# A change to a kernel

A Trainium2 kernel in raw Bass. Each change is traced through the code before it is run; then its result is given, and at the end why.

## The inputs

From the reference program:

~~~python
D_MODEL = 1024
BATCH = 1
SEQ = 1024
DEPTH = 1
SSM_WIDTH = D_MODEL // 2
SSM_GROUP = 16
SSM_GROUPS = SSM_WIDTH // SSM_GROUP
SSM_STATE = 64
N_HEADS = 8
HEAD_DIM = 64
ATTN_WIDTH = N_HEADS * HEAD_DIM
KV_DIM = HEAD_DIM
IDX_HEADS = 4
IDX_DIM = 64
INDEX_TOPK = 256
Q_BLOCK = 128
N_BRANCH = 2
D_FF = -(-8 * D_MODEL // (3 * 256)) * 256
RMS_EPS = 1e-6
DT_MIN = 1e-3
DT_MAX = 1e-1
IN_SIZES = (SSM_WIDTH, ATTN_WIDTH, KV_DIM, KV_DIM, IDX_HEADS * IDX_DIM, IDX_DIM, IDX_HEADS, N_BRANCH * D_MODEL)
IN_COLS = sum(IN_SIZES)
IN_SPLITS = tuple(int(s) for s in np.cumsum(IN_SIZES)[:-1])
DEPTH_2 = 2
SSD_HEAD_DIM = 64
SSD_WIDTH = D_MODEL
SSD_HEADS = SSD_WIDTH // SSD_HEAD_DIM
SSD_GROUPS = 4
SSD_STATE = 128
SSD_CONV = 4
SSD_CHUNK = 128
SSD_CONV_CH = SSD_WIDTH + 2 * SSD_GROUPS * SSD_STATE
DA_QK_DIM = 64
DA_V_DIM = 128
DA_HEADS = D_MODEL // DA_V_DIM
DA_QK_WIDTH = DA_HEADS * 2 * DA_QK_DIM
DA_WIDTH = DA_HEADS * DA_V_DIM
REL_BUCKETS = 32
REL_MAX_DIST = 128
def setup_inputs(seed=0):
    out = dict(first_inputs(seed))
    for name, value in second_inputs(seed + 1).items():
        if name != "x":
            out[name + "_2"] = value
    return out
def setup_inputs(seed=0):
    import zlib
    import numpy as np
    out = dict(_drawn_inputs(seed))
    spreads = {}
    factors = {'norm1_g': 3.127,
     'A_re': 8.0,
     'B_re': 3.105,
     'B_im': 3.172,
     'C_re': 3.15,
     'C_im': 3.205,
     'b_glu': 8.0,
     'q_norm_g': 8.0,
     'k_norm_g': 8.0,
     'idx_k_norm_g': 6.019}
    for name, (base, spread) in spreads.items():
        noise = np.random.default_rng([zlib.crc32(name.encode()), seed]).standard_normal(out[name].shape)
        drawn = base * np.exp(spread * noise) if base else spread * noise
        out[name] = __import__('jax').numpy.asarray(drawn.astype(out[name].dtype))
    for name, factor in factors.items():
        out[name] = (out[name] * factor).astype(out[name].dtype)
    return out
~~~

## The kernel

This version passes the check below. Parts that the changes do not touch are left out, as marked.

~~~python
from contextlib import ExitStack
import numpy as np
import concourse.bass as bass
from concourse import mybir
from concourse.alu_op_type import AluOpType as ALU
F32 = mybir.dt.float32
F32R = mybir.dt.float32r
U32 = mybir.dt.uint32
ACT = mybir.ActivationFunctionType
AX = mybir.AxisListType
P = 128
L = 1024
D = 1024
TT = L // P
KD = D // P
NC = 512
EPS = 1e-6
DMA = 16
# ... lines 19 to 43 left out
    def sb(self, name, shape, dt=F32, side="left"):
        return self.ctx.enter_context(self.nc.sbuf_tensor(f"{self.tag}_{name}", shape, dt, side=side))
    def ps(self, name, shape, dt=F32):
        return self.ctx.enter_context(self.nc.psum_tensor(f"{self.tag}_{name}", shape, dt))
    def sem(self, name):
        sem = self.ctx.enter_context(self.nc.semaphore(f"{self.tag}_{name}"))
        self.numbers.append(sem.num)
        return sem
# ... lines 52 to 55 left out
        self.eng, self.sem, self.base, self.n = eng, sem, 0, 0
# ... lines 57 to 64 left out
    def turn(self, r, per):
        self.start, self.per = self.base + self.n, per
        self.base, self.n = self.start + r * per, 0
    def end(self, turns):
        assert self.n == self.per, (self.n, self.per)
        self.base, self.n = self.start + turns * self.per, 0
# ... lines 71 to 119 left out
    def load(self, eng, sem):
        at = 0
        for src in self.loads:
            n = src.shape[1]
            eng.dma_start(self.raw[:, :, at:at + n], src.rearrange("(k p) n -> p k n", p=P)).then_inc(sem, DMA)
            at += n
# ... lines 126 to 131 left out
        sq = pl.sb("sq", [P, D])
# ... lines 133 to 135 left out
        pT = pl.ps("pT", [P, KD, NC])
        ld = [pl.sem(f"x_loaded{t}") for t in range(TT)]
# ... lines 138 to 142 left out
        mean = pl.sem("mean_ready")
        root = pl.sem("root_ready")
# ... lines 145 to 235 left out
        self.BC = pl.sb("s_BC", [P, 4, S_J, S_CH])
        self.Bn, self.Cn = self.BC[:, 0:2, :, :], self.BC[:, 2:4, :, :]
        self.cB = late.sb("s_cB", [P, 2, S_J, S_CH], side="right")
        self.wide = late.sb("s_wide", [P, S_CP], side="right")
# ... lines 240 to 249 left out
        self.loaded = pl.sem("s_parameters_loaded")
        self.loads = 2
    def load(self, eng):
        n = 3 * S_J
        eng.dma_start(self.small[:, 0:3, :], self.src[:, 0:n].rearrange("p (a j) -> p a j", a=3)).then_inc(self.loaded, DMA)
        eng.dma_start(self.BC[:, :, :, :], self.src[:, n:].rearrange("p (a j c) -> p a j c", a=4, c=S_CH)).then_inc(self.loaded, DMA)
    def cmul(self, eng, ln, o, a, b, shape, neg=False, at0=0):
# ... lines 257 to 288 left out
        w_ld = pl.sem("w_loaded")
        rounded = pl.sem("w_rounded")
        split = pl.sem("w_split")
        out_st = [pl.sem(f"out_stored{b}") for b in range(B)]
# ... lines 293 to 306 left out
                def load(c):
                    seg, col, width = chunks[c]
                    if c >= 2:
                        sp.wait_ge(split, c - 1)
                    sp.dma_start(raw[:, :, :width], seg[0].rearrange("(k p) n -> p k n", p=P)[:, :, col:col + width]).then_inc(w_ld, DMA)
# ... lines 312 to 477 left out
    NS = 3
# ... lines 479 to 485 left out
        sq = pl.sb("sq", [P, D])
        st = pl.sb("st", [P, 4, TT])
        acc = pl.ps("acc", [P, HT, 2, NC])
        pT = acc[:, :, :, :].rearrange("p t h n -> p (t h) n")
        ld = [pl.sem(f"item_loaded{s}") for s in range(2)]
        res_ld = pl.store_sem("residual_loaded")
        g_ld = pl.sem("gain_loaded")
        rounded = pl.sem("item_rounded")
# ... lines 494 to 499 left out
        mean = pl.sem("mean_ready")
        root = pl.sem("root_ready")
        inv = pl.sem("inverse_ready")
        out_st = pl.store_sem("out_stored")
# ... lines 504 to 670 left out
                def store(t):
                    if final:
                        pool.wait_ge(scaled, t + 1)
                    else:
                        pool.wait_ge(added, t + 1)
                    pool.dma_start(out[t * P:(t + 1) * P, :], y[:, t, :]).then_inc(out_st, DMA)
# ... lines 677 to 711 left out
        w_ld = [pl.sem(f"w_loaded{s}") for s in range(2)]
        rounded = pl.sem("w_rounded")
# ... lines 714 to 717 left out
        out_st = [pl.store_sem(f"out_stored{s}") for s in range(2)]
# ... lines 719 to 766 left out
                def store(i):
                    c, g = i // G, i % G
                    pool.wait_ge(gated, i + 1)
                    pool.dma_start(hT[c * CW + (g // 2) * P:c * CW + (g // 2 + 1) * P, (g % 2) * NC:(g % 2 + 1) * NC],
                                   h[:, i % 2, :]).then_inc(out_st[i % 2], DMA)
# ... lines 772 to 791 left out
        rounded = pl.sem("operand_rounded")
# ... lines 793 to 798 left out
        out_st = [pl.sem(f"out_stored{s}") for s in range(2)]
# ... lines 800 to 869 left out
    R = WI0 + I_H - Q0
# ... lines 871 to 874 left out
        xs = pl.sb("xs", [P, 2, 8, P])
        sq = pl.sb("sq", [P, 2, NH, A_D])
# ... lines 877 to 879 left out
        pT = pl.ps("pT", [P, 2, 8, P])
        acc = pl.ps("acc", [P, B, NC])
        ld = [pl.sem(f"rows_loaded{s}") for s in range(2)]
        g_ld = pl.sem("gains_loaded")
        ones = pl.sem("ones_ready")
        squared = pl.sem("squared")
        mean = pl.sem("mean_ready")
        root = pl.sem("root_ready")
# ... lines 888 to 895 left out
        out_st = [pl.sem(f"scan_stored{b}") for b in range(B)]
# ... lines 897 to 903 left out
                def store(i):
                    n, b = i // 2, i % B
                    sp.wait_ge(moved, i + 1)
                    if i % 2 == 0:
                        sp.dma_start(kept["WT"][:, n * NC:(n + 1) * NC], stage[:, b, :]).then_inc(out_st[b], DMA)
                    else:
                        g = 8 * (n // 2) + n % 2
                        sp.dma_start(kept["K"][:, g:g + 7:2, :], stage[0:S_CH, b, :].rearrange("p (g m) -> p g m", m=P)).then_inc(out_st[b], DMA)
# ... lines 912 to 944 left out
                def move(i):
                    b = i % B
                    act.wait_ge(made, i + 1)
                    if i >= B:
                        act.wait_ge(out_st[b], i // B * DMA)
                    if i % 2 == 0:
                        act.activation(stage[:, b, :], acc[:, b, :], ACT.Copy).then_inc(moved, 1)
                    else:
                        act.activation(stage[0:S_CH, b, :], acc[0:S_CH, b, :], ACT.Copy).then_inc(moved, 1)
# ... lines 954 to 1046 left out
        score = pl.sb("score", [P, sum(width)])
# ... lines 1048 to 1070 left out
        w_ld = [pl.sem(f"w_loaded{s}") for s in range(2)]
        rounded = pl.sem("w_rounded")
# ... lines 1073 to 1075 left out
        out_st = [pl.sem(f"out_stored{b}") for b in range(B)]
# ... lines 1077 to 1084 left out
                def load(c):
                    sp.dma_start(w[:, c % 2, :, :], Wv[:, :, c * CW:(c + 1) * CW]).then_inc(w_ld[c % 2], DMA)
# ... lines 1087 to 1235 left out
def attend_and_scan(nc, tag, F, V, M, ident, yT, p1, prm, kept, ysT):
# ... lines 1237 to 1249 left out
    with Place(nc, tag) as pl:
        raw = pl.sb("raw", [P, 2, L])
        X = pl.sb("X", [P, 2, 2, L], F32R)
# ... lines 1253 to 1258 left out
        yo = pl.sb("yo", [P, L])
# ... lines 1260 to 1279 left out
        skip_w, m8, bias = F[:, 7, 0:S_W], F[:, 7, S_W:S_W + S_J], F[:, 7, S_W + S_J:S_W + S_J + 4]
# ... lines 1281 to 1293 left out
        out_st = [pl.store_sem(f"out_stored{q}") for q in range(2)]
        uc_ld, wt_ld, e_ld, cp_ld, mt_ld, w_ld, skip_ld, bias_ld, m8_ld = (
            pl.sem(n) for n in ("inputs_loaded", "in_weights_loaded", "decays_loaded", "out_weights_loaded", "kernels_loaded",
                                "mix_weights_loaded", "skip_loaded", "mix_bias_loaded", "radius_loaded"))
# ... lines 1298 to 1302 left out
        skipped = pl.sem("skip_ready")
# ... lines 1304 to 1313 left out
        gate = pl.sem("mix_gates_ready")
        gated = pl.sem("mix_gated")
        s_st = pl.sem("scan_output_stored")
        with nc.Block() as block:
# ... lines 1318 to 1390 left out
                def turn(n):
                    qb, a = n % N // 2, n % 2
                    pe.wait_ge(expd, n + 1)
                    if n:
                        pe.wait_ge(moved, n)
                    for c in range(qb + 1):
                        mm = pe.transpose(pE[:, c, :], E[:, a, c * P:(c + 1) * P], ident[:, :])
                    mm.then_inc(turned, 1)
# ... lines 1399 to 1488 left out
                def mask(n):
                    qb, a = n % N // 2, n % 2
                    wide = (qb + 1) * P
                    dve.wait_ge(dots, n + 1)
                    if n >= 3:
                        dve.wait_ge(expd, n - 2)
                    dve.tensor_tensor_reduce(S[:, n % 3, 0:wide], pS[:, a, :, :].rearrange("p a b -> p (a b)")[:, 0:wide],
                                             M[:, mask_at(qb):mask_at(qb) + wide], -A_D ** -0.5, -GONE, ALU.add, ALU.min,
                                             least[:, n % 4, :]).then_inc(masked, 1)
# ... lines 1498 to 1606 left out
            def _(act):
# ... lines 1608 to 1612 left out
                def exps(n):
                    qb, a = n % N // 2, n % 2
                    wide = (qb + 1) * P
# ... lines 1616 to 1619 left out
                def move(n):
                    q, qb, a = n // 2, n % N // 2, n % 2
                    act.wait_ge(turned, n + 1)
                    if q >= 2:
                        act.wait_ge(summed, q - 1)
                    act.activation(ET[:, q % 2, 0:qb + 1, a, :], pE[:, 0:qb + 1, :], ACT.Copy).then_inc(moved, 1)
# ... lines 1626 to 1667 left out
H2, P2, G2, N2 = 16, 64, 4, 128
X2 = H2 * P2
XB2 = X2 + G2 * N2
# ... lines 1671 to 1673 left out
BUCKETS, MAX_DIST = 32, 128
# ... lines 1675 to 1677 left out
def even_inputs(nc, tag, XT, pre, rest, Wx, cw, cb, ident, bcT, xbt, rel_bias, one_hot, skew, far, lam, lam_src):
# ... lines 1679 to 1686 left out
    with Place(nc, tag) as pl:
# ... lines 1688 to 1700 left out
        wide = t[0:BUCKETS + 1, 1, :, :]
# ... lines 1702 to 1704 left out
        pT = pl.ps("pT", [P, 2, TT, P])
        rows = pT[:, 1, :, :].rearrange("p (i k) n -> p i (k n)", i=2)
        w_ld = [pl.sem(f"w_loaded{s}") for s in range(2)]
        rounded = pl.sem("w_rounded")
# ... lines 1709 to 1711 left out
        out_st = [pl.store_sem(f"out_stored{b}") for b in range(B)]
# ... lines 1713 to 1722 left out
        hidden = pl.sem("last_row_set")
# ... lines 1724 to 1739 left out
        with nc.Block() as block:
            @block.sync
            def _(sp):
# ... lines 1743 to 1746 left out
                for k in range(CONV):
                    sp.dma_start(kw[:, k, :], cw[k, :].rearrange("(c p) -> p c", p=P),
                                 allow_slow_non_contiguous=True).then_inc(kernel_ld, DMA)
# ... lines 1750 to 1758 left out
            def _(pe):
                def turn(m):
                    pe.wait_ge(gated, m + 1)
                    if m == 1:
                        pe.wait_ge(row_mv, D_H)
                    if m >= 2:
                        pe.wait_ge(kept, m - 1)
                    for k in range(TT):
                        mm = pe.transpose(pT[:, m % 2, k, :], y[:, m % 2, k * P:(k + 1) * P], ident[:, :])
                    mm.then_inc(turned, 1)
# ... lines 1769 to 1795 left out
            def _(act):
                def gate(m):
                    act.wait_ge(conved, m + 1)
                    act.activation(y[:, m % 2, :], y[:, m % 2, :], ACT.Silu).then_inc(gated, 1)
# ... lines 1800 to 1841 left out
            def _(dve):
# ... lines 1843 to 1852 left out
                def convolve(m):
                    s = m % 2
                    dve.wait_ge(moved, 2 * m + 2)
                    if m >= 2:
                        if m - 2 < TOKEN_TILES:
                            dve.wait_ge(turned, m - 1)
                        if m - 2 >= X2 // P:
                            dve.wait_ge(f_st[s], ((m - 2 - X2 // P) // 2 + 1) * DMA)
# ... lines 1861 to 1868 left out
                dve.memset(tab[BUCKETS:BUCKETS + 1, :], -HUGE).then_inc(hidden, 1)
                dve.memset(x[:, :, 0:CONV - 1], 0.0).then_inc(padded, 1)
                dve.wait_ge(small_ld, 6 * DMA)
                dve.wait_ge(hidden, 1)
                link(dve.tensor_scalar(tab[0:BUCKETS, :], tab[0:BUCKETS, :], D_QK ** 0.5, None, ALU.mult))
                dve.tensor_copy(wide[:, :, :], tab[:, :].unsqueeze(2).to_broadcast([BUCKETS + 1, D_H, P])).then_inc(wided, 1)
                for i in range(2):
                    link(dve.tensor_tensor(lp[:, i, :], lv[:, 2 * i, :], lv[:, 2 * i + 1, :], ALU.mult))
                dve.tensor_reduce(ls[:, 0:2], lp[:, :, :], AX.X, ALU.add).then_inc(dot, 1)
# ... lines 1878 to 1883 left out
                for i in range(N):
# ... lines 1885 to 1888 left out
                    if i in parts:
                        j = place[i]
                        dve.wait_ge(rest_hi, j + 1)
                        if j < B:
                            for s in range(2):
                                dve.wait_ge(f_st[s], (CONV_TILES - X2 // P) // 2 * DMA)
# ... lines 1895 to 1899 left out
            def _(pool):
                def store_features(m):
                    pool.wait_ge(gated, m + 1)
                    pool.dma_start(bcT[(m - X2 // P) * P:(m + 1 - X2 // P) * P, :], y[:, m % 2, :]).then_inc(f_st[m % 2], DMA)
                def store_tokens(m):
                    pool.wait_ge(kept, m + 1)
                    pool.dma_start(xbt[:, m * P:(m + 1) * P].rearrange("(k p) n -> p k n", p=P),
# ... lines 1907 to 1911 left out
                for i in range(N):
# ... lines 1913 to 1930 left out
                    if i % 2 == 0 and 2 <= i <= conv_groups and i // 2 - 1 >= X2 // P:
# ... lines 1932 to 1937 left out
                for s in range(2):
                    pool.wait_ge(f_st[s], (CONV_TILES - X2 // P) // 2 * DMA)
                    pool.wait_ge(t_st[s], TOKEN_TILES // 2 * DMA)
def ssd_mixer(nc, tag, dt, xbt, bcT, z, prm, ident, yT):
    NCH = TT
    KINDS = 6
    DT, EA, DS, EL, NA, A0 = range(KINDS)
    with Place(nc, tag) as pl:
        tri = pl.sb("tri", [P, P])
        neg = pl.sb("neg", [P, P])
        ones = pl.sb("ones", [P, P])
# ... lines 1949 to 1956 stand in the diff
        chain = pl.sem("dve")
        sums = pl.sem("sums")
        a_in = pl.sem("a_ready")
        pre = pl.sem("argument_ready")
        post = pl.sem("exponentials_ready")
        v2 = [v[:, i, :, :].rearrange("p c h -> p (c h)") for i in range(3)]
        p2 = [pr[:, i, :, :].rearrange("p c h -> p (c h)") for i in range(KINDS)]
        with nc.Block() as block:
            @block.sync
            def _(sp):
# ... lines 1967 to 1975 stand in the diff
                pool.memset(neg[:, :], 0.0).then_inc(made, 1)
                pool.memset(ones[:, :], 1.0).then_inc(made, 1)
                pool.wait_ge(made, 3)
                for t, fill in ((tri, 0.0), (neg, -HUGE)):
                    pool.affine_select(out=t[:, :], in_=t[:, :], compare_op=ALU.is_ge, fill=fill, base=0,
                                       pattern=[[1, P]], channel_multiplier=-1).then_inc(made, 1)
                pool.wait_ge(made, 5)
# ... lines 1983 to 1989 stand in the diff
                dve.tensor_scalar(v2[2], v2[0], 0.0, None, ALU.max).then_inc(pre, 1)
                dve.wait_ge(post, 3)
                link(dve.tensor_tensor(p2[DT], v2[0], v2[2], ALU.add))
                link(dve.tensor_scalar(hd[:, 2, :], hd[:, 2, :], -1.0, None, ALU.mult))
                dve.tensor_tensor(pr[:, A0, :, :], pr[:, DT, :, :], hd[:, 2, :].unsqueeze(1).to_broadcast([P, NCH, H2]),
                                  ALU.mult).then_inc(a_in, 1)
                dve.wait_ge(sums, 2)
                dve.wait_ge(post, 5)
                link(dve.tensor_scalar(p2[NA], v2[0], -1.0, None, ALU.mult))
# ... lines 1999 to 2005 stand in the diff
                act.wait_ge(post, 2)
                act.activation(v2[0], v2[1], ACT.Ln, bias=1.0).then_inc(post, 1)
                act.wait_ge(sums, 2)
                act.activation(v2[0], ps0[:, 0, :], ACT.Copy).then_inc(post, 1)
                act.activation(v2[1], ps0[:, 1, :], ACT.Copy).then_inc(post, 1)
                act.activation(p2[EA], ps0[:, 0, :], ACT.Exp)
                act.activation(p2[EL], ps0[:, 1, :], ACT.Exp)
                act.wait_ge(pre, 2)
                act.activation(p2[DS], v2[2], ACT.Exp).then_inc(s_act, 1)
                act.wait_ge(s_act, 1)
            @block.tensor
            def _(pe):
                pe.wait_ge(made, 5)
# ... lines 2019 to 2053 stand in the diff
        yd = pl.sem("diagonal_ready")
        yt = pl.sem("outputs_added")
        ns = pl.sem("new_state_ready")
        stt = pl.sem("state_ready")
        y2 = pl.sem("gated")
        sq = pl.sem("squares_summed")
        mn = pl.sem("mean_ready")
        rt = pl.sem("root_ready")
        iv = pl.sem("inverse_ready")
# ... lines 2063 to 2071 stand in the diff
        def heads(a):
            return a.rearrange("p (h q) -> p h q", q=P2)
# ... lines 2074 to 2235 stand in the diff
    exact = BUCKETS // 2
    large = exact + (np.log(np.maximum(n, 1).astype(np.float32) / exact) / np.log(MAX_DIST / exact)
                     * (BUCKETS - exact)).astype(np.int32)
    bucket = np.where(n < exact, n, np.minimum(large, BUCKETS - 1))
    bucket = np.where(rel < 0, BUCKETS, bucket)
    return (bucket[None, :] == np.arange(BUCKETS + 1)[:, None]).astype(np.float32)
def diff_attend(nc, tag, qkT, vg, skew, far, lam, subln, ident, yT):
    N = 2 * TT
    with Place(nc, tag) as pl:
        near = pl.sb("near", [P, D_H, NEAR])
        X = pl.sb("X", [P, 2, 6, L], F32R)
# ... lines 2247 to 2256 left out
        YT = pl.sb("YT", [P, TT, P])
        sw = pl.sb("sw", [P, 1])
        pS = pl.ps("pS", [P, 2, 2, NC])
        pE = pl.ps("pE", [P, TT, P])
        pO = pl.ps("pO", [P, 2, NC])
# ... lines 2262 to 2264 left out
        w_ld = pl.sem("weight_loaded")
# ... lines 2266 to 2268 left out
        passed_sp = pl.sem("passed_sync")
# ... lines 2270 to 2287 left out
        yt_free = pl.sem("YT_free")
        out_st = pl.store_sem("out_stored")
        def heads(eng, body):
            for h in range(D_H):
                body(h, h % 2, h // 2, h == 0, h == D_H - 1)
        with nc.Block() as block:
            @block.sync
            def _(sp):
                sp.dma_start(sw[:, :], subln.rearrange("(p o) -> p o", o=1), allow_slow_non_contiguous=True).then_inc(w_ld, DMA)
# ... lines 2297 to 2300 left out
                def body(h, s, r):
                    sp.wait_ge(gat, h + 1)
                    sp.sem_inc(passed_sp, 1)
                    for i in range(2):
                        sp.dma_start(VG[:, s, i, :, :], vg[:, bass.ds(i * D + h * P, P)].rearrange("(t p) d -> p t d", p=P)
                                     ).then_inc(vg_ld[s], DMA)
                for h in range(D_H):
                    body(h, h % 2, h // 2)
            @block.gpsimd
            def _(pool):
                pool.sem_inc(yt_free, 1)
                def load(h, s):
                    if h >= 2:
                        pool.wait_ge(logits_done, h - 1)
                    for q in range(2):
                        rows = slice(q * D_QK, (q + 1) * D_QK)
                        pool.dma_start(X[rows, s, 0:2, :], qkT[q][h * P:(h + 1) * P, :].rearrange("(a p) t -> p a t", a=2)).then_inc(x_ld[s], DMA)
                        for i in range(2):
                            pool.dma_start(X[rows, s, 2 + 2 * i:4 + 2 * i, :],
                                           qkT[i][D + h * P:D + (h + 1) * P, :].rearrange("(a p) t -> p a t", a=2)).then_inc(x_ld[s], DMA)
                def store(h):
                    pool.wait_ge(h_mv, 2 * h + 3)
                    pool.dma_start(yT[bass.ds(h * P, P), :], YT[:, :, :].rearrange("p a b -> p (a b)")).then_inc(out_st, DMA)
                    pool.wait_ge(out_st, (h + 1) * DMA)
                    pool.sem_inc(yt_free, 1)
# ... lines 2326 to 2332 left out
            def _(pe):
# ... lines 2334 to 2361 left out
                def turn(h, qb):
# ... lines 2363 to 2378 left out
                def body(h, s, r, first, last):
# ... lines 2380 to 2399 left out
            def _(dve):
# ... lines 2401 to 2405 left out
                def gate(h, s):
                    dve.wait_ge(hn, h + 1)
                    dve.wait_ge(vg_ld[s], (h // 2 + 1) * 2 * DMA)
                    dve.tensor_tensor(O[:, s, :, :], O[:, s, :, :], VG[:, s, 1, :, :], ALU.mult).then_inc(gat, 1)
                def bias(h, s, qb):
# ... lines 2411 to 2432 left out
                def norm(h, s):
# ... lines 2434 to 2448 left out
                def body(h, s, r, first, last):
# ... lines 2450 to 2468 left out
            def _(act):
# ... lines 2470 to 2485 left out
                def exps(h, qb):
                    m, w = h * TT + qb, (qb + 1) * P
                    act.wait_ge(comb, m + 1)
                    for a in range(2):
                        act.wait_ge(masked, 2 * m + a + 3)
                        act.activation(E[:, qb % 2, a, 0:w], S[:, qb % 2, a, 0:w], ACT.Exp, scale=-1.0, bias=mx[:, qb % 4, a, 0:1],
                                       accum_out=mx[:, qb % 4, a, 2:3]).then_inc(expd, 1)
                def move(h, qb):
                    m = h * TT + qb
                    act.wait_ge(turned, m + 3)
                    act.wait_ge(summed, m + 1)
                    act.activation(ET[:, qb % 2, 0:qb + 1, :], pE[:, 0:qb + 1, :], ACT.Copy).then_inc(moved, 1)
                def squares(h, s, qb):
                    m = h * TT + qb
                    act.wait_ge(kept, m + 3)
                    act.wait_ge(sqd, m + 1)
                    act.activation(junk[:, qb % 2, :], O[:, s, qb, :], ACT.Square, accum_out=hs[:, s, 0, qb:qb + 1]).then_inc(sqd, 1)
                def root(h, s):
                    act.wait_ge(hm, h + 1)
                    act.activation(hs[:, s, 2, :], hs[:, s, 1, :], ACT.Sqrt).then_inc(hr, 1)
                def body(h, s, r, first, last):
# ... lines 2507 to 2530 left out
R_H, R_D = 16, 128
R_W = R_H * R_D
LEVELS = 7
HALVES = [P >> (i + 1) for i in range(LEVELS)]
SUBS = LEVELS + 2
HP = P // 2
# ... lines 2537 to 2546 left out
def odd_recurrence(nc, tag, XT, W, lower, masks, norm_w, ident, yT, pre):
    C = TT
# ... lines 2549 to 2577 left out
    with Place(nc, tag) as pl:
# ... lines 2579 to 2582 left out
        ones = pl.sb("ones", [P, P])
        nw = pl.sb("nw", [P, 1])
        Q = pl.sb("Q", [P, 2, L])
        F = pl.sb("F", [P, 3, L])
# ... lines 2587 to 2593 left out
        AT = pl.sb("AT", [P, 2, C, P])
        EL = pl.sb("EL", [P, 2, C])
        ST = pl.sb("ST", [P, R_D])
# ... lines 2597 to 2599 left out
        YT = pl.sb("YT", [P, C, P])
# ... lines 2601 to 2605 left out
        loaded = pl.sem("loaded")
# ... lines 2607 to 2610 left out
        w_ld = pl.sem("w_loaded")
        rounded = pl.sem("w_rounded")
# ... lines 2613 to 2620 left out
        ds = pl.sem("exponents_ready")
        es = pl.sem("exponentials_ready")
        qk = pl.sem("factors_ready")
        pr = pl.sem("product_ready")
# ... lines 2625 to 2628 left out
        tr = pl.sem("transposed")
# ... lines 2630 to 2639 left out
        yt_free = pl.sem("YT_free")
        out_st = pl.sem("out_stored")
# ... lines 2642 to 2657 left out
        with nc.Block() as block:
            @block.sync
            def _(sp):
                def load(o):
                    what, h = head_of(o)
                    if o >= 2:
                        sp.wait_ge(split, o - 1)
                    for i in range(2):
                        col = (2 * what + i) * R_W + h * R_D
                        sp.dma_start(raw[:, :, i * P:(i + 1) * P], Wv[:, :, col:col + P]).then_inc(w_ld, DMA)
# ... lines 2668 to 2705 left out
                def turn(key, of):
                    k = turns[key]
                    if k:
                        pe.wait_ge(tm, k)
                    for c in range(4):
                        mm = pe.transpose(pK[:, c, :], of(4 * key[2] + c), ident[:, :])
                    mm.then_inc(tr, 1)
# ... lines 2713 to 2761 left out
            def _(dve):
# ... lines 2763 to 2793 left out
                def step(n, j):
# ... lines 2795 to 2819 left out
                    if A and j < LEVELS:
                        h = HALVES[j]
                        dve.wait_ge(es, n * LEVELS + j + 1)
                        for e in range(2):
                            for w, x, u in ((1, Q, 1 - e), (0, KK, e)):
                                d = factors(n, j, w)[:, :, :, u, :]
                                last = dve.tensor_tensor(d, sides(x[:, s, :], h)[:, :, e, :, u, :], d, ALU.mult)
# ... lines 2827 to 2875 left out
                def move(key, dst):
                    k = turns[key]
                    act.wait_ge(tr, k + 1)
                    if key[0] == "O":
                        act.activation(dst[:, 0::2, :], pK[:, 0::2, :], ACT.Copy, scale=nw[:, :])
                        act.activation(dst[:, 1::2, ::-1], pK[:, 1::2, :], ACT.Copy, scale=nw[:, :]).then_inc(tm, 1)
                    else:
                        act.activation(dst, pK[:, :, :], ACT.Copy).then_inc(tm, 1)
# ... lines 2884 to 2938 left out
            def _(pool):
# ... lines 2940 to 2951 left out
                def exponents(n, j):
# ... lines 2953 to 2956 left out
                    for e in range(2):
# ... lines 2958 to 2960 left out
                        last = pool.tensor_tensor(factors(n, j, 0)[:, :, :, e, :], mid, b[:, :, :, e, :], ALU.subtract)
# ... lines 2962 to 3003 left out
    xbt, bcT = scratch("x_b", L, 2 * X2), scratch("b_c", 2 * G2 * N2, L)
    qkT = tuple(nc.dram_tensor(n, (2 * D, L), F32R, kind="Internal").ap() for n in ("q_k_hi", "q_k_lo"))
    vg, skew = scratch("v_g", L, 2 * D), scratch("skew", P * D_H * SKEW)
    yT, x3 = scratch("y_even", 2 * D, L), scratch("x3", L, D)
    yhT = scratch("y_odd", R_W, L)
    with ExitStack() as ctx:
        ident = ctx.enter_context(nc.sbuf_tensor("ident", [P, P], F32))
# ... lines 3011 to 3088 left out
~~~

## The check

Each version is built for the chip and then run in the instruction-level simulator with its race detector on. The run must end, and the outputs must be finite and agree with the reference within bounds. A version can fail by a data race, a semaphore race, a deadlock, NaN or inf, wrong values, a read of memory that it has not written, or a refusal by the build. The simulator fills memory that was never written with NaN and refuses most reads of bytes that still belong to an earlier tile.

## Change 1, to the kernel above

~~~diff
--- before.py
+++ after.py
@@ -1949,8 +1949,7 @@
         pr = pl.sb("pr", [P, KINDS, NCH, H2])
         v = pl.sb("v", [P, 3, NCH, H2])
         hd = pl.sb("hd", [P, 4, H2])
-        nw = pl.sb("nw", [P, KD])
-        ps0 = pl.ps("ps0", [P, 2, NCH * H2])
+        ps0 = pl.ps("ps0", [P, 4, NCH * H2])
         loaded = pl.sem("loaded")
         made = pl.sem("masks_made")
         s_act = pl.sem("act")
@@ -1967,9 +1966,7 @@
                 sp.dma_start(pr[:, DT, :, :], dt.rearrange("(c p) h -> p c h", p=P)).then_inc(loaded, DMA)
                 for i, n in ((0, "dt_bias"), (1, "A_log"), (3, "D")):
                     sp.dma_start(hd[:, i, :], prm[n].partition_broadcast(P)).then_inc(loaded, DMA)
-                sp.dma_start(nw[:, :], prm["norm_w"].rearrange("(k p) -> p k", p=P),
-                             allow_slow_non_contiguous=True).then_inc(loaded, DMA)
-                sp.wait_ge(loaded, 5 * DMA)
+                sp.wait_ge(loaded, 4 * DMA)
             @block.gpsimd
             def _(pool):
                 pool.memset(tri[:, :], 1.0).then_inc(made, 1)
@@ -1983,7 +1980,7 @@
             @block.vector
             def _(dve):
                 link = Link(dve, chain)
-                dve.wait_ge(loaded, 5 * DMA)
+                dve.wait_ge(loaded, 4 * DMA)
                 link(dve.tensor_tensor(v[:, 0, :, :], pr[:, DT, :, :], hd[:, 0, :].unsqueeze(1).to_broadcast([P, NCH, H2]),
                                        ALU.add))
                 link(dve.scalar_tensor_tensor(v2[1], v2[0], -1.0, v2[0], ALU.mult, ALU.max))
@@ -1999,7 +1996,7 @@
                 dve.tensor_tensor(v2[2], v2[1], v2[0], ALU.subtract).then_inc(pre, 1)
             @block.scalar
             def _(act):
-                act.wait_ge(loaded, 5 * DMA)
+                act.wait_ge(loaded, 4 * DMA)
                 act.activation(hd[:, 2, :], hd[:, 1, :], ACT.Exp).then_inc(post, 1)
                 act.wait_ge(pre, 1)
                 act.activation(v2[1], v2[1], ACT.Exp, scale=-1.0).then_inc(post, 1)
@@ -2019,35 +2016,37 @@
                 pe.wait_ge(a_in, 1)
                 pe.matmul(ps0[:, 0, :], tri[:, :], p2[A0], start=True, stop=True, skip_group_check=True).then_inc(sums, 1)
                 pe.matmul(ps0[:, 1, :], ones[:, :], p2[A0], start=True, stop=True, skip_group_check=True).then_inc(sums, 1)
-        X = pl.sb("X", [P, 2, X2 + G2 * N2])
-        BC = pl.sb("BC", [P, 2, 2 * G2, P])
-        Z = pl.sb("Z", [P, 2, X2])
-        cp = pl.sb("cp", [P, 2, KINDS, H2])
-        TA = pl.sb("TA", [P, H2, P])
-        R = pl.sb("R", [P, 2, 4, P])
+        NS = 3
+        X = pl.sb("X", [P, NS, XB2])
+        BC = pl.sb("BC", [P, NS, 2 * G2, P])
+        Z = pl.sb("Z", [P, NS, X2])
         LT = pl.sb("LT", [P, 2, 4, P])
         SC = pl.sb("SC", [P, H2, P])
         Xd = pl.sb("Xd", [P, X2])
         Xs = pl.sb("Xs", [P, X2])
         XD = pl.sb("XD", [P, X2])
-        Y = pl.sb("Y", [P, X2])
+        Y = pl.sb("Y", [P, 2, X2])
         SQ = pl.sb("SQ", [P, X2])
         ST = pl.sb("ST", [P, X2])
-        YT = pl.sb("YT", [P, KD, P])
-        sm = pl.sb("sm", [P, 4])
+        YT = pl.sb("YT", [P, 2, KD, P])
+        sm = pl.sb("sm", [P, 2, 4])
+        wide = pl.sb("wide", [P, X2])
+        hidden = pl.sb("hidden", [P, P], F32R)
+        unit = pl.sb("unit", [P, P], F32R)
         pCB = pl.ps("pCB", [P, G2, P])
         pR = pl.ps("pR", [P, 2, 4, P])
         pYd = pl.ps("pYd", [P, H2, P2])
         pYo = pl.ps("pYo", [P, X2])
-        ld = [pl.sem(f"chunk_loaded{s}") for s in range(2)]
-        cop = pl.sem("values_copied")
-        ta = pl.sem("triangle_ready")
+        pT = ps0
+        ld = [pl.sem(f"chunk_loaded{s}") for s in range(NS)]
+        w_ld = pl.sem("norm_weight_loaded")
+        rounded = pl.sem("mask_rounded")
         xd = pl.sem("dt_x_ready")
         xs = pl.sem("decayed_x_ready")
+        xk = pl.sem("skip_ready")
         y1 = pl.sem("skip_added")
         cbS = pl.sem("CB_ready")
         rS = pl.sem("sums_ready")
-        msk = pl.sem("sums_masked")
         lt = pl.sem("decay_ready")
         sc = pl.sem("scores_ready")
         yo = pl.sem("off_diagonal_ready")
@@ -2063,9 +2062,7 @@
         yn = pl.sem("normed")
         tr = pl.sem("transposed")
         ev = pl.sem("features_moved")
-        out_st = pl.sem("out_stored")
-        passed_sp = pl.sem("passed_sync")
-        yt_free = pl.sem("YT_free")
+        out_st = [pl.sem(f"out_stored{s}") for s in range(2)]
         chain2 = pl.sem("dve2")
         def bc64(a):
             return a.unsqueeze(2).to_broadcast([P, H2, P2])
@@ -2074,162 +2071,213 @@
         with nc.Block() as block:
             @block.sync
             def _(sp):
-                sp.sem_inc(yt_free, 1)
-                def load(c, s):
-                    sp.dma_start(X[:, s, :], xbt[bass.ds(c * P, P), 0:XB2]).then_inc(ld[s], DMA)
-                    sp.dma_start(BC[:, s, :, :], bcT[:, bass.ds(c * P, P)].rearrange("(g n) l -> n g l", n=P)
-                                 ).then_inc(ld[s], DMA)
-                    sp.dma_start(Z[:, s, :], z[bass.ds(c * P, P), :]).then_inc(ld[s], DMA)
+                def load(c):
+                    s = c % NS
+                    if c >= NS:
+                        sp.wait_ge(y2, c - NS + 1)
+                        sp.wait_ge(ns, c - NS + 1)
+                    sp.dma_start(X[:, s, :], xbt[c * P:(c + 1) * P, 0:XB2]).then_inc(ld[s], DMA)
+                    sp.dma_start(BC[:, s, :, :], bcT[:, c * P:(c + 1) * P].rearrange("(g n) l -> n g l", n=P)).then_inc(ld[s], DMA)
+                    sp.dma_start(Z[:, s, :], z[c * P:(c + 1) * P, :]).then_inc(ld[s], DMA)
                 def store(c):
-                    sp.wait_ge(ev, 2 * c + 3)
-                    sp.sem_inc(passed_sp, 1)
-                    sp.dma_start(yT[:, bass.ds(c * P, P)].rearrange("(k p) l -> p k l", p=P), YT[:, :, :]
-                                 ).then_inc(out_st, DMA)
-                    sp.wait_ge(out_st, (c + 1) * DMA)
-                    sp.sem_inc(yt_free, 1)
-                load(0, 0)
-                load(1, 1)
-                def body(c, s, r):
-                    sp.wait_ge(tr, 2 * c + 6)
-                    sp.sem_inc(passed_sp, 1)
-                    load(c + 2, s)
+                    sp.wait_ge(ev, 2 * c + 2)
+                    sp.dma_start(yT[:, c * P:(c + 1) * P].rearrange("(k p) l -> p k l", p=P), YT[:, c % 2, :, :]).then_inc(out_st[c % 2], DMA)
+                load(0)
+                sp.dma_start(wide[:, :], prm["norm_w"].partition_broadcast(P)).then_inc(w_ld, DMA)
+                load(1)
+                load(2)
+                for c in range(NCH):
+                    if c + NS < NCH:
+                        load(c + NS)
                     store(c)
-                pairs(sp, NCH - 2, body)
-                store(NCH - 2)
-                store(NCH - 1)
+                for s in range(2):
+                    sp.wait_ge(out_st[s], NCH // 2 * DMA)
             @block.gpsimd
             def _(pool):
-                def body(c, s, r):
-                    pool.wait_ge(tr, 2 * c + 2)
-                    pool.tensor_copy(cp[:, s, :, :].unsqueeze(2), pr[:, :, bass.ds(c, 1), :]).then_inc(cop, 1)
-                    pool.wait_ge(cop, c + 1)
-                    if s == 1:
-                        pool.wait_ge(rS, 4 * c)
-                    else:
-                        pool.wait_ge(yt, c + 1)
-                    pool.tensor_tensor(TA[:, :, :], tri[:, :].unsqueeze(1).to_broadcast([P, H2, P]),
-                                       cp[:, s, A0, :].unsqueeze(2).to_broadcast([P, H2, P]), ALU.mult).then_inc(ta, 1)
-                    pool.wait_ge(ld[s], (r + 1) * 3 * DMA)
-                    pool.wait_ge(yd, c + 1)
-                    pool.tensor_tensor(heads(Xd[:, :]), heads(X[:, s, 0:X2]), bc64(cp[:, s, DT, :]), ALU.mult).then_inc(xd, 1)
+                def by_dt(c):
+                    pool.wait_ge(ld[c % NS], (c // NS + 1) * 3 * DMA)
+                    if c:
+                        pool.wait_ge(yd, c)
+                    pool.tensor_tensor(heads(Xd[:, :]), heads(X[:, c % NS, 0:X2]), bc64(pr[:, DT, c, :]), ALU.mult).then_inc(xd, 1)
                     pool.wait_ge(xd, c + 1)
-                    pool.wait_ge(ns, c + 1)
-                    pool.tensor_tensor(heads(Xs[:, :]), heads(Xd[:, :]), bc64(cp[:, s, DS, :]), ALU.mult).then_inc(xs, 1)
-                    pool.tensor_tensor(heads(XD[:, :]), heads(X[:, s, 0:X2]), bc64(hd[:, 3, :]), ALU.mult).then_inc(xs, 1)
-                    pool.wait_ge(xs, 2 * c + 2)
-                    pool.wait_ge(yt, c + 2)
-                    pool.tensor_tensor(Y[:, :], Y[:, :], XD[:, :], ALU.add).then_inc(y1, 1)
-                pairs(pool, NCH, body)
+                pool.tensor_copy(hidden[:, :], neg[:, :]).then_inc(rounded, 1)
+                pool.wait_ge(rounded, 1)
+                pool.tensor_copy(unit[:, :], ident[:, :]).then_inc(rounded, 1)
+                pool.wait_ge(rounded, 2)
+                by_dt(0)
+                for c in range(NCH):
+                    if c + 1 < NCH:
+                        if c:
+                            pool.wait_ge(ns, c)
+                        pool.tensor_tensor(heads(Xs[:, :]), heads(Xd[:, :]), bc64(pr[:, DS, c, :]), ALU.mult).then_inc(xs, 1)
+                        pool.wait_ge(xs, c + 1)
+                    pool.tensor_tensor(heads(XD[:, :]), heads(X[:, c % NS, 0:X2]), bc64(hd[:, 3, :]), ALU.mult).then_inc(xk, 1)
+                    pool.wait_ge(xk, c + 1)
+                    if c + 1 < NCH:
+                        by_dt(c + 1)
+                    pool.wait_ge(yt, c + 1)
+                    pool.tensor_tensor(Y[:, c % 2, :], Y[:, c % 2, :], XD[:, :], ALU.add).then_inc(y1, 1)
+                    pool.wait_ge(y1, c + 1)
             @block.tensor
             def _(pe):
-                pe.sem_inc(yd, 1)
-                pe.sem_inc(ns, 1)
-                pe.sem_inc(tr, 4)
-                def body(c, s, r):
-                    pe.wait_ge(ld[s], (r + 1) * 3 * DMA)
-                    pe.wait_ge(yt, c + 1)
+                def keys(c):
+                    s = c % NS
+                    pe.wait_ge(ld[s], (c // NS + 1) * 3 * DMA)
+                    if c:
+                        pe.wait_ge(sc, G2 * c)
                     for g in range(G2):
                         mm = pe.matmul(pCB[:, g, :], BC[:, s, g, :], BC[:, s, G2 + g, :], start=True, stop=True,
                                        skip_group_check=True)
                     mm.then_inc(cbS, 1)
-                    pe.wait_ge(ta, c + 1)
-                    pe.wait_ge(ev, 2 * c + 1)
-                    for i in range(G2):
-                        pe.wait_ge(msk, 4 * c + i + 1)
-                        pe.matmul(pR[:, i % 2, :, :], ones[:, :], TA[:, 4 * i:4 * i + 4, :], start=True,
-                                  stop=True).then_inc(rS, 1)
+                def sums(c, i):
+                    k = G2 * c + i
+                    if k >= 2:
+                        pe.wait_ge(lt, k - 1)
+                    for h in range(4):
+                        pe.matmul(pR[:, i % 2, h, :], pr[:, A0, c, 4 * i + h:4 * i + h + 1].to_broadcast([P, P]), tri[:, :],
+                                  start=True, stop=False, skip_group_check=True)
+                    pe.matmul(pR[:, i % 2, :, :], unit[:, :], hidden[:, :].unsqueeze(1).to_broadcast([P, 4, P]), start=False,
+                              stop=True, skip_group_check=True).then_inc(rS, 1)
+                def off_diagonal(c):
                     pe.wait_ge(stt, c + 1)
                     for g in range(G2):
-                        mm = pe.matmul(pYo[:, g * 256:(g + 1) * 256], BC[:, s, G2 + g, :], ST[:, g * 256:(g + 1) * 256],
+                        mm = pe.matmul(pYo[:, g * 256:(g + 1) * 256], BC[:, c % NS, G2 + g, :], ST[:, g * 256:(g + 1) * 256],
                                        start=True, stop=True, skip_group_check=True)
                     mm.then_inc(yo, 1)
+                def diagonal(c):
                     pe.wait_ge(xd, c + 1)
+                    if c:
+                        pe.wait_ge(yt, c)
                     for h in range(H2):
                         if h % 4 == 0:
-                            pe.wait_ge(sc, 4 * c + h // 4 + 3)
+                            pe.wait_ge(sc, G2 * c + h // 4 + 1)
                         mm = pe.matmul(pYd[:, h, :], SC[:, h, :], Xd[:, h * P2:(h + 1) * P2], start=True, stop=True,
                                        skip_group_check=True)
                     mm.then_inc(yd, 1)
-                    pe.wait_ge(xs, 2 * c + 2)
-                    pe.wait_ge(yt, c + 2)
+                def new_state(c):
+                    pe.wait_ge(xs, c + 1)
+                    pe.wait_ge(yt, c + 1)
                     for g in range(G2):
-                        mm = pe.matmul(pYo[:, g * 256:(g + 1) * 256], X[:, s, X2 + g * P:X2 + (g + 1) * P],
+                        mm = pe.matmul(pYo[:, g * 256:(g + 1) * 256], X[:, c % NS, X2 + g * P:X2 + (g + 1) * P],
                                        Xs[:, g * 256:(g + 1) * 256], start=True, stop=True, skip_group_check=True)
                     mm.then_inc(ns, 1)
+                def turn(c):
                     pe.wait_ge(yn, c + 1)
                     for h in range(2):
+                        if 2 * c + h:
+                            pe.wait_ge(ev, 2 * c + h)
                         for k in range(4):
-                            kk = 4 * h + k
-                            mm = pe.transpose(pR[:, h, k, :], Y[:, kk * P:(kk + 1) * P], ident[:, :])
+                            mm = pe.transpose(pT[:, k, :], Y[:, c % 2, (4 * h + k) * P:(4 * h + k + 1) * P], ident[:, :])
                         mm.then_inc(tr, 1)
-                pairs(pe, NCH, body)
+                pe.wait_ge(rounded, 2)
+                keys(0)
+                sums(0, 0)
+                sums(0, 1)
+                for c in range(NCH):
+                    sums(c, 2)
+                    sums(c, 3)
+                    off_diagonal(c)
+                    if c:
+                        turn(c - 1)
+                    diagonal(c)
+                    if c + 1 < NCH:
+                        keys(c + 1)
+                        sums(c + 1, 0)
+                        sums(c + 1, 1)
+                        new_state(c)
+                turn(NCH - 1)
             @block.scalar
             def _(act):
-                act.sem_inc(lt, 2)
-                def body(c, s, r):
-                    for i in range(G2):
-                        act.wait_ge(msk, 4 * c + i + 3)
-                        act.wait_ge(sc, 4 * c + i + 1)
-                        for h in range(4):
-                            e = act.activation(LT[:, i % 2, h, :], R[:, i % 2, h, :], ACT.Exp,
-                                               bias=cp[:, s, NA, 4 * i + h:4 * i + h + 1])
-                        e.then_inc(lt, 1)
+                def decays(c, i):
+                    k = G2 * c + i
+                    act.wait_ge(rS, k + 1)
+                    if k >= 2:
+                        act.wait_ge(sc, k - 1)
+                    for h in range(4):
+                        e = act.activation(LT[:, i % 2, h, :], pR[:, i % 2, h, :], ACT.Exp, bias=pr[:, NA, c, 4 * i + h:4 * i + h + 1])
+                    e.then_inc(lt, 1)
+                def squares(c):
                     act.wait_ge(y2, c + 1)
-                    act.activation(SQ[:, :], Y[:, :], ACT.Square, accum_out=sm[:, 0:1]).then_inc(sq, 1)
+                    if c:
+                        act.wait_ge(sq, c)
+                    act.activation(SQ[:, :], Y[:, c % 2, :], ACT.Square, accum_out=sm[:, c % 2, 0:1]).then_inc(sq, 1)
+                def root(c):
                     act.wait_ge(mn, c + 1)
-                    act.activation(sm[:, 2:3], sm[:, 1:2], ACT.Sqrt).then_inc(rt, 1)
-                pairs(act, NCH, body)
+                    act.activation(sm[:, c % 2, 2:3], sm[:, c % 2, 1:2], ACT.Sqrt).then_inc(rt, 1)
+                def move(c):
+                    if c >= 2:
+                        act.wait_ge(out_st[c % 2], c // 2 * DMA)
+                    for h in range(2):
+                        act.wait_ge(tr, 2 * c + h + 1)
+                        act.activation(YT[:, c % 2, 4 * h:4 * h + 4, :], pT[:, :, :], ACT.Copy).then_inc(ev, 1)
+                for c in range(NCH):
+                    decays(c, 0)
+                    if c:
+                        squares(c - 1)
+                    decays(c, 1)
+                    decays(c, 2)
+                    if c:
+                        root(c - 1)
+                    decays(c, 3)
+                    if c:
+                        move(c - 1)
+                squares(NCH - 1)
+                root(NCH - 1)
+                move(NCH - 1)
             @block.vector
             def _(dve):
-                dve.sem_inc(msk, 2)
-                dve.sem_inc(sc, 2)
-                dve.sem_inc(ev, 1)
-                dve.sem_inc(yt, 1)
                 link = Link(dve, chain2)
-                link(dve.memset(ST[:, :], 0.0))
-                dve.sem_inc(stt, 1)
-                def body(c, s, r):
-                    if s == 0:
-                        link.turn(r, 4)
-                    def mask(i):
-                        dve.wait_ge(rS, 4 * c + i + 1)
-                        dve.wait_ge(lt, 4 * c + i + 1)
-                        dve.tensor_tensor(R[:, i % 2, :, :], pR[:, i % 2, :, :],
-                                          neg[:, :].unsqueeze(1).to_broadcast([P, 4, P]), ALU.add).then_inc(msk, 1)
-                    mask(0)
+                def score(c, i):
+                    k = G2 * c + i
+                    dve.wait_ge(lt, k + 1)
                     dve.wait_ge(cbS, c + 1)
+                    if c:
+                        dve.wait_ge(yd, c)
+                    dve.tensor_tensor(SC[:, 4 * i:4 * i + 4, :], LT[:, i % 2, :, :], pCB[:, i, :].unsqueeze(1).to_broadcast([P, 4, P]),
+                                      ALU.mult).then_inc(sc, 1)
+                def add_state(c):
+                    dve.wait_ge(ns, c + 1)
+                    dve.tensor_tensor(ST[:, :], ST[:, :], pYo[:, :], ALU.add).then_inc(stt, 1)
+                def gate(c):
+                    dve.wait_ge(y1, c + 1)
+                    dve.tensor_tensor(Y[:, c % 2, :], Y[:, c % 2, :], Z[:, c % NS, :], ALU.mult).then_inc(y2, 1)
+                def mean(c):
+                    dve.wait_ge(sq, c + 1)
+                    dve.tensor_scalar(sm[:, c % 2, 1:2], sm[:, c % 2, 0:1], 1.0 / X2, EPS, ALU.mult, ALU.add).then_inc(mn, 1)
+                def norm(c):
+                    dve.wait_ge(rt, c + 1)
+                    dve.reciprocal(sm[:, c % 2, 3:4], sm[:, c % 2, 2:3]).then_inc(iv, 1)
+                    dve.wait_ge(iv, c + 1)
+                    if c == 0:
+                        dve.wait_ge(w_ld, DMA)
+                    dve.scalar_tensor_tensor(Y[:, c % 2, :], Y[:, c % 2, :], sm[:, c % 2, 3:4], wide[:, :], ALU.mult, ALU.mult).then_inc(yn, 1)
+                dve.memset(ST[:, :], 0.0).then_inc(stt, 1)
+                for c in range(NCH):
+                    score(c, 0)
+                    if c:
+                        add_state(c - 1)
+                        gate(c - 1)
+                    score(c, 1)
+                    if c:
+                        mean(c - 1)
+                    score(c, 2)
+                    if c:
+                        norm(c - 1)
+                    score(c, 3)
+                    dve.wait_ge(yo, c + 1)
+                    if c >= 2:
+                        dve.wait_ge(tr, 2 * (c - 1))
+                    y = Y[:, c % 2, :]
+                    link(dve.tensor_tensor(heads(y), heads(pYo[:, :]), bc64(pr[:, EA, c, :]), ALU.mult))
                     dve.wait_ge(yd, c + 1)
-                    for i in range(G2):
-                        if i + 1 < G2:
-                            mask(i + 1)
-                        dve.wait_ge(lt, 4 * c + i + 3)
-                        dve.tensor_tensor(SC[:, 4 * i:4 * i + 4, :], LT[:, i % 2, :, :],
-                                          pCB[:, i, :].unsqueeze(1).to_broadcast([P, 4, P]), ALU.mult).then_inc(sc, 1)
-                    dve.wait_ge(yo, c + 1)
-                    dve.wait_ge(tr, 2 * c + 4)
-                    link(dve.tensor_tensor(heads(Y[:, :]), heads(pYo[:, :]), bc64(cp[:, s, EA, :]), ALU.mult))
-                    dve.wait_ge(yd, c + 2)
-                    dve.tensor_tensor(heads(Y[:, :]), heads(Y[:, :]), pYd[:, :, :], ALU.add).then_inc(yt, 1)
-                    link(dve.tensor_tensor(heads(ST[:, :]), heads(ST[:, :]), bc64(cp[:, s, EL, :]), ALU.mult))
-                    dve.wait_ge(y1, c + 1)
-                    dve.tensor_tensor(Y[:, :], Y[:, :], Z[:, s, :], ALU.mult).then_inc(y2, 1)
-                    dve.wait_ge(ns, c + 2)
-                    dve.tensor_tensor(ST[:, :], ST[:, :], pYo[:, :], ALU.add).then_inc(stt, 1)
-                    dve.wait_ge(sq, c + 1)
-                    dve.tensor_scalar(sm[:, 1:2], sm[:, 0:1], 1.0 / X2, EPS, ALU.mult, ALU.add).then_inc(mn, 1)
-                    dve.wait_ge(rt, c + 1)
-                    dve.reciprocal(sm[:, 3:4], sm[:, 2:3]).then_inc(iv, 1)
-                    dve.wait_ge(iv, c + 1)
-                    dve.tensor_scalar(Y[:, :], Y[:, :], sm[:, 3:4], None, ALU.mult).then_inc(yn, 1)
-                    dve.wait_ge(yt_free, c + 1)
-                    for h in range(2):
-                        dve.wait_ge(tr, 2 * c + h + 5)
-                        dve.tensor_tensor(YT[:, 4 * h:4 * h + 4, :], pR[:, h, :, :],
-                                          nw[:, 4 * h:4 * h + 4].unsqueeze(2).to_broadcast([P, 4, P]),
-                                          ALU.mult).then_inc(ev, 1)
-                    if s == 1:
-                        link.end(NCH // 2)
-                pairs(dve, NCH, body)
+                    dve.tensor_tensor(heads(y), heads(y), pYd[:, :, :], ALU.add).then_inc(yt, 1)
+                    if c + 1 < NCH:
+                        if c == 0:
+                            dve.wait_ge(stt, 1)
+                        link(dve.tensor_tensor(heads(ST[:, :]), heads(ST[:, :]), bc64(pr[:, EL, c, :]), ALU.mult))
+                gate(NCH - 1)
+                mean(NCH - 1)
+                norm(NCH - 1)
 def bucket_one_hot():
     rel = 2 * P - 1 - np.arange(SKEW)
     n = np.maximum(rel, 0)
~~~

### Trace

1. The diff, hunk by hunk.
 - First hunk: `nw` goes; `ps0` grows from `[P, 2, 128]` to `[P, 4, 128]`.
 - Loads: one DMA goes, and three waits drop from `5 * DMA` to `4 * DMA`.
 - Allocations: `NS = 3` slots for `X`, `BC`, `Z`; two-slot `Y`, `YT`, `sm`; new `wide`, `hidden`, `unit`; `cp`, `TA`, `R` go; `pT = ps0`; semaphores `cop`, `ta`, `msk`, `passed_sp`, `yt_free` go, and `w_ld`, `rounded`, `xk` come.
 - Sync, Pool, PE, ACT, DVE bodies: unrolled over `NCH` = 8. The decay sums become four matmuls plus a mask matmul. ACT reads `pR` and moves `pT`.

2. PSUM size. `ps0` is 4·128·4 = 2048 B, one bank. `pCB` is 1 bank, `pR` 2, `pYd` 16·64·4 = 4096 B, 2 banks, and `pYo` 2. The sum is 8 of 8, so it fits exactly.

3. Load counts. `pr` is 1 DMA and `hd` is 3, so 4·16 = 64 matches `4 * DMA`. `wide` is awaited by `dve.wait_ge(w_ld, DMA)` in `norm(0)`. `hidden` and `unit` are written by Pool before `pe.wait_ge(rounded, 2)`. Every new name has a writer.

4. Slot reuse. `load(3)` waits `y2` ≥ 1 and `ns` ≥ 1. Does that cover every reader of slot 0? `Z` is read by `gate(0)`, which is `y2`. `X` is read by Pool's XD and Xd, both waited before `y1`, which precedes `y2`; PE's last read of `X` is `new_state(0)`, and its last read of `BC`, in `off_diagonal(0)`, is issued before that. The largest demand, `load(7)`, needs `ns` ≥ 5, and `ns` reaches 7. Each `ld[s]` wait is a full multiple of 48, with the next load issued only after consumers passed. Sound.

5. Is there a cycle? Chunk 1, by hand. PE issues `keys(1)` (waits `sc` ≥ 4), `sums(1,0)` (k=4, `lt` ≥ 3), `sums(1,1)` (`lt` ≥ 4), then `new_state(0)` (`xs` ≥ 1, `yt` ≥ 1). ACT runs `decays(1,0)`, then `squares(0)` on `y2` ≥ 1. DVE runs `score(1,0)`, `add_state(0)` on `ns` ≥ 1, then `gate(0)`; Pool's y1 add comes after `by_dt(1)`, which needs `yd` ≥ 1 from `diagonal(0)`, already issued. Then `sums(1,2)` waits `lt` ≥ 5, and `off_diagonal(1)` waits `stt` ≥ 2, given by the memset and `add_state(0)`. `turn(0)` waits `yn` ≥ 1 from `norm(0)` after `score(1,2)`, which needs `lt` ≥ 7; `root(0)` follows `decays(1,2)` on ACT and `mean(0)` was earlier. No cycle. The last chunk skips `new_state` and the state update consistently.

6. Memory order. `pR[:, i % 2]` is rewritten only after `lt` ≥ k−1, so the ACT read of k−2 is complete. `LT` waits `sc` ≥ k−1. `pCB` waits `sc` ≥ 4c. `pYo` is rewritten by `off_diagonal(c)` after `stt`, and by `new_state(c)` after `yt` ≥ c+1. `Y[c % 2]` at c=2 waits `tr` ≥ 2, the end of `turn(0)`. `pT` is guarded by `ev` and `tr`. `YT` at c=2 waits `out_st[0]` ≥ 16, whose store(0) is already issued. `ST` is scaled after `yo` ≥ c+1. These counts all hold.

7. Now the values in `sums(0,0)`. The four lines are `pe.matmul(pR[:, i % 2, h, :], pr[:, A0, c, ...].to_broadcast([P, P]), tri[:, :], start=True, stop=False, ...)` for h = 0..3, then `pe.matmul(pR[:, i % 2, :, :], unit[:, :], hidden..., start=False, stop=True, ...)`. Intended: out[m, l] is the running sum of A0 up to l, plus neg[m, l]. The operand algebra is right: `tri[k, l]` is 1 where l ≥ k, and `unit` passes `hidden` through.

8. Do the four partial sums survive until the mask is added? Each slice is 128 fp32 = 512 B, so `pR[:, i % 2, :, :]` is one 2048 B bank. The Trainium skill's PSUM page states that a matmul with `first_mm` clears the written bits of the whole 2 KiB bank on the quadrants it writes, not only of its own columns, and that a matmul without it overwrites where the bit is clear. Trip h=0 sets the bits of columns 0..127. Trip h=1 with `start=True` clears them and sets 128..255. h=2 clears those. h=3 leaves only columns 384..511 set. The mask matmul therefore adds on h=3 and overwrites h=0, 1, 2 with bare 0 or −HUGE. `skip_group_check=True` switches off the group check, judging by its name, so nothing there is seen to stop it.

9. What follows. ACT computes `Exp` of `pR` with `bias=pr[:, NA, ...]`. `NA` is minus the running sum of A0, where A0 = dt·(−exp(A_log)), so `NA` is positive and grows along the chunk. For three heads in four, an unmasked place l ≥ m gives exp(NA[m]) rather than exp(sum[l] − sum[m]) ≤ 1. It is never at most 1. For fp32 overflow the sum over up to 128 tokens must pass about 88, an average dt·A of 0.69.

10. Does it pass 88? The drawing of `dt_bias` and `A_log` is left out. With dt up to about 0.1 and A up to about 16, a common range, 128·0.1·16 is over 200, so at least one of the 12 damaged heads plausibly overflows. Then `LT` holds inf, `SC` = inf times `pCB` of either sign, and the matmul with `Xd` mixes +inf and −inf into NaN in `pYd`. The norm spreads that over the row. If no head reaches 88, the exponential itself is finite but grossly wrong.

11. Remaining places. `hidden` and `unit` are F32R on both sides of the mask matmul; the others are fp32 on both sides. Pool touches only SBUF. The moving size is 512, within one bank. ACT reads PSUM and writes SBUF, legal. New SBUF growth is modest; the total cannot be formed from what is printed.

12. Weighing. Ordering, counts and PSUM space hold. The certain fault is the bank-wide clearing of written bits by repeated `start=True`, on every schedule. Its first face should be overflow of the exponential to inf, then NaN; finite wrong values is the rival, depending on unseen inputs. Forecast: failure with NaN or inf.

Verdict before the run: it produces NaN or inf (chance of passing: 7 in 100).

### Result

The version produced NaN or inf.

~~~text
NonfiniteError: dt.float32@ssd_pR_set:[[1024, 128], [1, 128]]_acted has 1596 nonfinite elements, 9.7412109375%
~~~

## Trying a fix

Steps 8 to 10 found it. ssd_pR_set is `pR`, 1024 values per partition, read 128 columns at a time by `decays`. Its 1596 nonfinite elements equal 56·57/2, the unmasked places of the last 56 rows, where `exp(NA)` overflows. Only h = 0 may start.

~~~diff
--- before.py
+++ after.py
@@ -2136,5 +2136,5 @@
                     for h in range(4):
                         pe.matmul(pR[:, i % 2, h, :], pr[:, A0, c, 4 * i + h:4 * i + h + 1].to_broadcast([P, P]), tri[:, :],
-                                  start=True, stop=False, skip_group_check=True)
+                                  start=h == 0, stop=False, skip_group_check=True)
                     pe.matmul(pR[:, i % 2, :, :], unit[:, :], hidden[:, :].unsqueeze(1).to_broadcast([P, 4, P]), start=False,
                               stop=True, skip_group_check=True).then_inc(rS, 1)
~~~

The h = 0 matmul clears the bank's bits; h = 1 to 3 find their own columns clear and overwrite, leaving all 512 bits set. The mask matmul then adds everywhere, so unmasked exponents are at most about zero. The other `start=True` groups in this mixer never accumulate. No wait, count or space changes. The remaining risk is a fault hidden so far in the rewritten ordering or the norm; the counts of chunks 0 to 7 appear to hold. Chance of passing: 88 in 100.

The patched version passed the check.

The run confirms that one opener, at h = 0, is enough: no waits changed, and the check, which compares values, passes. That the 1596 places lie in the last 56 rows is inferred from the count and was not printed. The patch cures the fault and gives up no overlap and no part of the change. No other printed group in this mixer accumulates, so none needs the same mend. The patched version was not run on a chip.

## Why change 1 failed

The deciding rule is in the Trainium skill's page on PSUM: a `first_mm` matmul clears the written bits of the whole bank on the quadrants it writes, and a later matmul without it overwrites where the bit is clear. Before the change, one `start=True` matmul from `ones` and `TA` filled each bank of `pR`, and DVE added `neg` on the way into `R`, so nothing accumulated in PSUM. A chip would be harmed: the page measured this on trn2, with no error raised.

The trace in hindsight. The forecast was right by the right cause, and step 8 decided it. The result settles the doubt left in steps 10 and 12, whether `NA` passes about 88; that rested on left-out drawing lines and a guessed "common range". The message shows non-finite elements already in what is likely the exponential's output, before the NaN mixing in `pYd` that step 10 describes.

The patched version keeps the waits checked in steps 4 to 6, and it passed.

To carry over. When several matmuls with `start=True` write slices of one PSUM bank and a later `start=False` matmul is to add to them all, track the written bits over the whole bank in the quadrants written: of slices in the same quadrants, only the last opener's columns still accumulate. On trn2, with the slices on disjoint columns, let only the first matmul issued into the bank and those quadrants open it, or finish adding to each slice before the next opener is issued.
